# A change to a kernel

A Trainium2 kernel in raw Bass. Each change is traced through the code before it is run; then its result is given, and at the end why.

## The inputs

From the reference program:

~~~python
D_MODEL = 1024
BATCH = 1
SEQ = 512
DEPTH = 1
HEAD_DIM = 64
SWA_Q_HEADS = 8
SWA_KV_HEADS = 2
SWA_GROUP = SWA_Q_HEADS // SWA_KV_HEADS
WINDOW = 128
DIFF_HEADS = 4
DIFF_V_DIM = 2 * HEAD_DIM
SWA_WIDTH = SWA_Q_HEADS * HEAD_DIM
DIFF_WIDTH = DIFF_HEADS * DIFF_V_DIM
MIX_WIDTH = SWA_WIDTH + DIFF_WIDTH
QA_COLS = SWA_Q_HEADS * HEAD_DIM
KA_COLS = SWA_KV_HEADS * HEAD_DIM
VA_COLS = SWA_KV_HEADS * HEAD_DIM
QB_COLS = DIFF_HEADS * 2 * HEAD_DIM
KB_COLS = DIFF_HEADS * 2 * HEAD_DIM
VB_COLS = DIFF_HEADS * DIFF_V_DIM
IN_COLS = QA_COLS + KA_COLS + VA_COLS + QB_COLS + KB_COLS + VB_COLS
IN_SPLITS = (QA_COLS, QA_COLS + KA_COLS, QA_COLS + KA_COLS + VA_COLS,
             QA_COLS + KA_COLS + VA_COLS + QB_COLS,
             QA_COLS + KA_COLS + VA_COLS + QB_COLS + KB_COLS)
Q_BLOCK = 128
D_FF = 4 * D_MODEL
CONV_WIDTH = 3
EPS = 1e-6
N_HEADS = 16
ATTN_WIDTH = N_HEADS * HEAD_DIM
KV_LATENT = 128
IDX_HEADS = 8
IDX_DIM = 64
TOPK_MAX = 256
RNN_WIDTH = 1024
def setup_inputs(seed=0):
    out = dict(first_inputs(seed))
    for name, value in second_inputs(seed + 1).items():
        if name != "x":
            out[name + "_2"] = value
    return out
def setup_inputs(seed=0):
    import zlib
    import numpy as np
    out = dict(_drawn_inputs(seed))
    spreads = {}
    factors = {'diff_lq1': 8.0,
     'conv_b': 2.714,
     'norm_gain_2': 6.655,
     'b_merge_2': 37.799,
     'kv_norm_gain_2': 8.0,
     'idx_ln_gain_2': 8.0,
     'idx_ln_bias_2': 8.0,
     'conv_b_2': 24.26,
     'b_rg_a_2': 64.0,
     'b_rg_x_2': 64.0,
     'final_norm_gain_2': 31.111}
    for name, (base, spread) in spreads.items():
        noise = np.random.default_rng([zlib.crc32(name.encode()), seed]).standard_normal(out[name].shape)
        drawn = base * np.exp(spread * noise) if base else spread * noise
        out[name] = __import__('jax').numpy.asarray(drawn.astype(out[name].dtype))
    for name, factor in factors.items():
        out[name] = (out[name] * factor).astype(out[name].dtype)
    return out
~~~

## The kernel

This version passes the check below. Parts that the changes do not touch are left out, as marked.

~~~python
from contextlib import ExitStack
import concourse.bass as bass
from concourse import mybir
F32 = mybir.dt.float32
F32R = mybir.dt.float32r
I32 = mybir.dt.int32
ALU = mybir.AluOpType
ACT = mybir.ActivationFunctionType
AX_X = mybir.AxisListType.X
P = 128
S = 512
D = 1024
DC = D // P
NB = S // P
# ... lines 15 to 54 left out
def build(nc, panels, xT, cols_in, lamv_in, wi_in, rgw_in, uk_in, uv_in, outT):
    spill = nc.dram_tensor("x2_spill", (P, DC, S), F32, kind="Internal").ap()
    with ExitStack() as ctx:
        KB = 1024
        ARENA0 = 16512 + 32
        def at(name, shape, kb, dt=F32):
            size = 4
            for n in shape[1:]:
                size *= n
            assert kb * KB + size <= 207.5 * KB, (name, kb, size)
            return nc.alloc_sbuf_tensor_at(name, shape, dt, offset=ARENA0 + int(kb * KB))
# ... lines 66 to 68 left out
        XH = at("XH", [P, DC, S], 16, F32R)
        XL = at("XL", [P, DC, S], 32, F32R)
# ... lines 71 to 115 left out
        MD = at("MD", [P, 1152], 166)
# ... lines 117 to 126 left out
        KT = at("KT", [P, 2, S], 142)
        SGA = at("SGA", [P, 2, S], 146)
        VV = at("VV", [P, 2, NB, P], 187)
        NEC = at("NEC", [P, P], 204)
        SQ2 = at("SQ2", [P, DC, S], 118)
        COL = at("COL", [P, NCOLS], 196)
        EC = at("EC", [P, S], 198)
        IDN = at("IDN", [P, P], 200)
        O1024 = at("O1024", [P, P], 200.5)
# ... lines 136 to 142 stand in the diff
        PX = ctx.enter_context(nc.psum_tensor("PX", [P, 4, S], F32))
        BANKS = {"n2": [PX[:, 1, :], PX[:, 0, :], PX[:, 2, :], PG[:, 1, :], PX[:, 3, :], PG[:, 0, :]],
                 "n4": [PX[:, 0, :], PX[:, 1, :], PX[:, 2, :], PX[:, 3, :], PG[:, 0, :], PG[:, 1, :]]}
        for banks in BANKS.values():
            banks += banks[:2]
        TURN = {"n2": 0, "n4": 1}
        def col(name, k, n=1):
            return COL[:, COLS[name] + k:COLS[name] + k + n] if isinstance(k, int) else \
                COL[:, bass.ds(k + COLS[name], n)]
# ... lines 152 to 178 left out
        SSB = small(NB)
        MSV = small(NB)
        MSR = small(NB)
        RTK = small(3 * NB)
# ... lines 183 to 197 left out
        dve_step = sem("dve_step")
        named = {}
        def once(name):
            if name not in named:
                named[name] = sem(name)
            return named[name]
# ... lines 204 to 236 left out
        def _(pool):
            pool.memset(O1024[:], 1.0 / 1024).then_inc(consts, 1)
            pool.memset(IDN[:], 0.0).then_inc(consts, 1)
            pool.wait_ge(consts, 2)
            pool.affine_select(out=IDN[:], in_=IDN[:], compare_op=ALU.not_equal, fill=1.0, base=0,
# ... lines 242 to 254 left out
            for p in range(2, NPANELS):
                if LO_ON_DVE[p]:
                    continue
                s = p % 2
                pool.wait_ge(w_hi, p + 1)
                if LO_ON_DVE[p - 1]:
                    pool.wait_ge(w_lo, p)
                for q in range(4):
                    piece = slice(512 * q, 512 * q + 512)
                    ins = pool.tensor_tensor(WL[:, s].rearrange("p a b -> p (a b)")[:, piece], RAW[:, s, piece],
                                             WH[:, s].rearrange("p a b -> p (a b)")[:, piece].bitcast(F32), ALU.subtract)
# ... lines 266 to 272 stand in the diff
                order = [(m, c) for m in range(2) for c in range(DC)]
                if ready is not None:
                    order = [(m, c) for c in range(DC) for m in range(2)]
                for m, c in order:
                    if ready is not None and m == 0:
                        pe.wait_ge(ready[0], ready[1] + c + 1)
                    ms = slice(m * P, (m + 1) * P)
                    o = PG[:, 2 * s + m, :]
                    pe.matmul(o, WH[:, s, c, ms], xh[:, c, :], start=(c == 0), stop=False)
                    pe.matmul(o, WH[:, s, c, ms], xl[:, c, :], start=False, stop=False)
# ... lines 283 to 288 stand in the diff
                if piece == 0:
                    pe.wait_ge(w_lo, p + 1)
                    pe.wait_ge(evac, p - 1)
                passes = [(m, c, w, x) for m in range(2) for c in range(DC) for w, x in ((WH, XH), (WH, XL), (WL, XH))]
                for n in range(6 * piece, 6 * piece + 6):
                    m, c, w, x = passes[n]
                    mm = pe.matmul(PG[:, 2 * s + m, :], w[:, s, c, m * P:(m + 1) * P], x[:, c, :],
# ... lines 296 to 306 stand in the diff
            def mean_square(name, parts, bank=1, warm=0):
                for k, (signal, value, tile) in enumerate(parts):
                    if warm and k == 2:
                        keep_warm(8)
                    pe.wait_ge(signal, value)
                    mm = pe.matmul(PX[:, bank, :], O1024[:], tile, start=(k == 0), stop=(k == len(parts) - 1))
                mm.then_inc(once(name + "_sum"), 1)
            def keep_warm(n):
                for _ in range(n):
                    pe.matmul(PX[:, 3, 0:P], O1024[:], O1024[:], start=True, stop=True)
            def gemm_sums(name, norm, src, xh=XH, xl=XL, ready=None):
                gemm(name, xh, xl, ready)
                acc, sq = once(norm + "_acc"), once(norm + "_sq")
                mean_square(norm, [(acc, 1, src[:, 0, :]), (acc, 1, src[:, 1, :]), (sq, 4, src[:, 6, :]), (sq, 4, src[:, 7, :])],
                            warm=1)
                if name != "out2":
# ... lines 323 to 331 stand in the diff
                pe.wait_ge(w_lo, p + 1)
                if half == 0:
                    pe.wait_ge(evac, p - 2)
                for t in range(NB):
                    o = PG[:, (t + 2) % NB, :] if f else PX[:, t, :]
                    ts = slice(t * P, (t + 1) * P)
                    for c in range(4):
                        wh, wl = (w[:, p % 2].rearrange("p a b -> p (a b)")[:, c * S:(c + 1) * S] for w in (WH, WL))
                        ah, al = (a[:, q % 2, 4 * half + c, ts] for a in (AH, AL))
                        pe.matmul(o, ah, wh, start=(half == 0 and c == 0), stop=False)
                        pe.matmul(o, al, wh, start=False, stop=False)
                        mm = pe.matmul(o, ah, wl, start=False, stop=(half == 1 and c == 3))
                    if half == 1 and t < NB - 1:
                        mm.then_inc(once("dn_tile"), 1)
                mm.then_inc(panel_done, 1)
            def turn_back(norm, y, c, tiles):
                for t in tiles:
                    o = BANKS[norm][c][:, t * P:(t + 1) * P]
                    src = y[:, t, c * P:(c + 1) * P]
# ... lines 351 to 357 stand in the diff
                pe.wait_ge(once("tok_scaled"), 2 * TURN[norm] + 2)
                for c in range(4):
                    turn_back(norm, y, c, (0, 1))
                pe.wait_ge(once("tok_factor"), 4 * TURN[norm] + 3)
                for c in range(4):
                    turn_back(norm, y, c, (2,))
                turn_back(norm, y, 4, (0, 1, 2))
                last_out()
                turn_back(norm, y, 5, (0, 1, 2))
                pe.wait_ge(once("tok_factor"), 4 * TURN[norm] + 4)
                for c in range(6):
                    turn_back(norm, y, c, (3,))
            def turn_rest(norm, y, new):
                def chunk_done(c):
                    pe.wait_ge(once(new), c + 1)
                    turn_back(norm, y, 6 + c, range(NB))
                return chunk_done
# ... lines 375 to 378 left out
            def turn_values(t, bank):
                tile = 5 if t == 0 else 13 + t
                for b in range(NB):
                    mm = pe.transpose(PX[:, bank, b * P:(b + 1) * P], PROJ[:, tile, b * P:(b + 1) * P], IDN[:])
                mm.then_inc(once("v_turned"), 1)
            def fill_piece(n):
                k, piece = divmod(n, 8)
                m, quarter = divmod(piece, 4)
# ... lines 387 to 394 left out
                for c in (2 * quarter, 2 * quarter + 1):
                    for w, x in ((WH, XH), (WH, XL), (WL, XH)):
                        mm = pe.matmul(PX[:, 2, :], w[:, s, c, m * P:(m + 1) * P], x[:, c, :],
                                       start=(c == 0 and w is WH and x is XH), stop=(c == DC - 1 and w is WL))
# ... lines 399 to 404 left out
            def out_pass(o, p, t, c, c0, xh_first=False):
                s = p % 2
                wh, wl = (w[:, s].rearrange("p a b -> p (a b)")[:, (c - c0) * S:(c - c0 + 1) * S] for w in (WH, WL))
                xh, xl = (x[:, c, t * P:(t + 1) * P] for x in (XH, XL))
                pe.matmul(o, xh, wh, start=(c == c0), stop=False)
                pe.matmul(o, xl, wh, start=False, stop=False)
                return pe.matmul(o, xh, wl, start=False, stop=(c == c0 + 3))
# ... lines 412 to 456 left out
            def att_turn(w):
# ... lines 458 to 461 left out
                if w < 16:
                    for m in range(2):
                        for b in range(1 if qb == 0 else 2):
                            to = m * 256 + (P if qb == 0 else b * P)
                            mm = pe.transpose(PX[:, 0, to:to + P], PD[w % 3][:, m, b * P:(b + 1) * P], IDN[:])
                else:
                    for kb in range(qb + 1):
                        mm = pe.transpose(PX[:, 0, kb * P:(kb + 1) * P], PD[w % 3][:, 0, kb * P:(kb + 1) * P], IDN[:])
# ... lines 470 to 551 left out
            turn_all("n2", Y4, lambda: pe.wait_ge(evac, FIRST["out1"][0] + 4))
            def unit_turn(pre, src, u, qb, maps):
# ... lines 554 to 556 left out
                for m in range(maps):
                    for kb in range(qb + 1):
                        mm = pe.transpose(PX[:, m, kb * P:(kb + 1) * P], src[u % 3][:, m, kb * P:(kb + 1) * P], IDN[:])
                mm.then_inc(once(pre + "_turned"), 1)
            gemm_norm("up0", "n3", SQY, "x2_split", chunk_done=turn_rest("n2", Y4, "x2_new"))
            gemm("up1")
            for q, nxt in enumerate(["up2", "up3", None, None]):
# ... lines 564 to 566 left out
                if nxt:
                    gemm(nxt)
            turn_all("n4", F4, lambda: pe.wait_ge(evac, FIRST["dn3"][0] + 4))
            def w_idx():
                pe.wait_ge(once("wi_split"), 2)
                for c in range(DC):
                    o = PX[0:8, 0, :]
                    pe.matmul(o, WIH[:, c, :], XH[:, c, :], start=(c == 0), stop=False)
                    pe.matmul(o, WIL[:, c, :], XH[:, c, :], start=False, stop=False)
                    mm = pe.matmul(o, WIH[:, c, :], XL[:, c, :], start=False, stop=(c == DC - 1))
# ... lines 577 to 585 left out
            def turns():
                pe.wait_ge(once("wxt"), 1)
                pe.wait_ge(once("ln_x"), 1)
                for b in range(NB):
                    mm = pe.transpose(PX[:, 3, b * 8:(b + 1) * 8], WXT[0:8, b * P:(b + 1) * P], IDN[0:8, 0:8])
                mm.then_inc(once("wx_turned"), 1)
            gemm_norm("in2a", "n5", SQF, "x3_split", {1: w_idx, 2: kv_sums, 3: ln_sums, 4: turns},
                      turn_rest("n4", F4, "x3_new"))
# ... lines 594 to 606 left out
            gemm("xr")
            p0 = FIRST["rg"][0]
            pe.wait_ge(loaded_b2, 48)
            for t in range(4):
# ... lines 611 to 617 left out
                one_panel(p0 + 2 * t, p0 % 2)
                one_panel(p0 + 2 * t + 1, (p0 + 1) % 2)
            gemm("wr", RH, RL, ready=(once("rg_lo"), 0))
            def filler(u):
                k, piece = divmod(u, 8)
                m, quarter = divmod(piece, 4)
# ... lines 624 to 632 left out
                for c in (2 * quarter, 2 * quarter + 1):
                    for w, x in ((WH, XH), (WH, XL), (WL, XH)):
                        mm = pe.matmul(PX[:, 2, :], w[:, s, c, m * P:(m + 1) * P], x[:, c, :],
                                       start=(c == 0 and w is WH and x is XH), stop=(c == DC - 1 and w is WL))
# ... lines 637 to 675 left out
            one_panel(FIRST["ga"][0], FIRST["ga"][0] % 2)
# ... lines 677 to 701 left out
            for k in range(1, 4):
                one_panel(FIRST["mga"][0] + k, (FIRST["mga"][0] + k) % 2)
            gemm("ap", RH, OLO, ready=(once("o_split"), 0))
            gemm_sums("out2", "n6", GA, ready=(once("m_split"), 0))
        @block.scalar
        def _(act):
            step_ = Count(act_step)
            def hi(p, s, turn):
                act.wait_ge(raw_in[s], turn * 16 + 16)
                act.activation(WH[:, s].rearrange("p a b -> p (a b)"), RAW[:, s, :], ACT.Copy).then_inc(w_hi, 1)
# ... lines 712 to 724 left out
            def hi_squares(name, norm, dst, src):
                p0 = FIRST[name][0]
                for k in range(4):
# ... lines 728 to 731 left out
                    act.activation(dst[:, 2 * k:2 * k + 2, :], src[:, 2 * k:2 * k + 2, :], ACT.Square)\
                        .then_inc(once(norm + "_sq"), 1)
            def factor(name, dst, bank=1, count=1):
# ... lines 735 to 737 left out
                step_(act.activation(dst, PX[:, bank, :], ACT.Ln, bias=EPST))
                act.wait_ge(act_step, step_.n)
                act.activation(dst, dst, ACT.Exp, scale=-0.5).then_inc(once(name + "_r"), 1)
            def half_squares(norm, y, t, f, dump):
                act.activation(dump[:, 4 * f + t, :], y[:, t, f * S:(f + 1) * S], ACT.Square,
                               accum_out=(SSB if f else SSA)[:, t:t + 1]).then_inc(once("tok_sum"), 1)
            def token_factors(norm, y, last_out, dump, ahead):
                for t in range(NB):
                    if t < 3:
                        act.wait_ge(once("tok_y"), 3 * TURN[norm] + t + 1)
                    else:
                        act.wait_ge(*last_out)
                    half_squares(norm, y, t, 1, dump)
                    if t == 0:
                        act.wait_ge(once("tok_half"), TURN[norm] + 1)
# ... lines 753 to 761 stand in the diff
                for k in range(4):
                    act.activation(dst[:, 2 * k:2 * k + 2, :], src[:, 2 * k:2 * k + 2, :], ACT.Square)\
                        .then_inc(once(name + "_sq"), 1)
            def split(name, ready, src, cname=None, dst=XH, tiles=range(DC)):
                for c in tiles:
                    if ready is not None:
                        act.wait_ge(once(ready), c + 1)
                    if cname is None:
                        act.activation(dst[:, c, :], src[:, c, :], ACT.Copy).then_inc(once(name), 1)
                    else:
                        act.activation(dst[:, c, :], src[:, c, :], ACT.Copy, scale=col(cname, c)).then_inc(once(name), 1)
# ... lines 773 to 776 left out
            for k in range(4):
                act.wait_ge(loaded_x[k], 16)
                for c in (2 * k, 2 * k + 1):
                    act.activation(XH[:, c, :], XT[:, c, :], ACT.Copy, scale=col("attn_pre", c)).then_inc(once("x1_hi"), 1)
# ... lines 781 to 785 left out
            act.activation(SP[:, 8:16], SP[:, 0:8], ACT.Exp, scale=-1.0).then_inc(once("lru_exp"), 1)
# ... lines 787 to 790 left out
            def copy_values(t, bank):
                act.wait_ge(once("v_turned"), t + 1)
                dst = VA[:].rearrange("p a b -> p (a b)") if t == 0 else VB[:, t - 1].rearrange("p a b -> p (a b)")
                act.activation(dst, PX[:, bank, :], ACT.Copy).then_inc(once("v_copied"), 1)
            def att_exp(w):
# ... lines 796 to 798 left out
                for m in range(2):
                    ins = act.activation(PD[s][:, m, 0:n], PD[s][:, m, 0:n], ACT.Exp, bias=NM3[:, 2 * s + m:2 * s + m + 1],
                                         scale=-1.0, accum_out=DEN3[:, 2 * s + m:2 * s + m + 1])
                ins.then_inc(once("att_exp"), 1)
            def att_copy(w):
# ... lines 804 to 809 left out
                if w < 16 and qb == 0:
                    ins = act.activation(PTW[:, b, :, 0:P], turned[:, :, P:256], ACT.Copy)
                elif w < 16:
                    ins = act.activation(PTW[:, b, :, qb * 256 - P:qb * 256 + P], turned, ACT.Copy)
                else:
                    ins = act.activation(PTD[:, b, 0:qb + 1, qb * P:(qb + 1) * P],
                                         PX[:, 0, 0:(qb + 1) * P].rearrange("p (a b) -> p a b", b=P), ACT.Copy)
                ins.then_inc(once("att_copied"), 1)
            def unit_copy(pre, dst, u, qb, maps):
                act.wait_ge(once(pre + "_turned"), u + 1)
                for m in range(maps):
                    ins = act.activation(dst(m, qb), PX[:, m, 0:(qb + 1) * P].rearrange("p (a b) -> p a b", b=P), ACT.Copy)
# ... lines 822 to 826 left out
            def mix_hi(k, tiles=None):
                for c in tiles or [3 + k]:
                    act.wait_ge(once("mix_y"), c + 1)
                    act.activation(XH[:, c, :], MIX[:, c, :], ACT.Copy).then_inc(once("mix_hi"), 1)
# ... lines 831 to 860 left out
            for t in range(NB):
                if t % 2 == 0:
                    act.wait_ge(*((once("y1_out"), 1) if t == 0 else (evac, FIRST["out1"][0] + 3)))
                half_squares("n2", Y4, t, 0, SQY)
            token_factors("n2", Y4, (evac, FIRST["out1"][0] + 4), SQY, FIRST["out1"][0] + 3)
# ... lines 866 to 868 left out
            def up(q):
                p0 = FIRST[f"up{q}"][0]
                def conv0(c, k, b, p):
                    act.wait_ge(evac, p + 1)
                    for m in range(2):
                        ins = act.activation(C[:, b, m, :], U[:, b, m, :], ACT.Identity,
                                             bias=col("cb", k + 32 * m), scale=col("cw2", k + 32 * m))
                    ins.then_inc(once("conv0"), 1)
                def a_hi(c, n, b):
                    act.wait_ge(once("a_ready"), n)
                    act.activation(AH[:, q % 2, c, :] if isinstance(c, int) else
                                   AH[:, q % 2, bass.ds(c, 1), :].rearrange("p a n -> p (a n)"),
                                   Z[:, b, :], ACT.Copy).then_inc(once("a_hi"), 1)
                def tanh(n, b):
                    act.wait_ge(once("inner"), n)
                    act.activation(Z[:, b, :], Z[:, b, :], ACT.Tanh, scale=0.7978845608028654).then_inc(once("tanh"), 1)
# ... lines 885 to 911 left out
            for t in range(NB):
                if t % 2 == 0:
                    act.wait_ge(*((once("f_out"), 1) if t == 0 else (evac, p0 + 2)))
                half_squares("n4", F4, t, 0, SQF)
            hi_ahead(p0 + 2)
            token_factors("n4", F4, (evac, p0 + 4), SQF, p0 + 3)
# ... lines 918 to 923 left out
            act.activation(WIH[:], WIR[:], ACT.Copy).then_inc(once("wi_hi"), 1)
            p0 = FIRST["in2a"][0]
            for t in range(7):
# ... lines 927 to 934 left out
                if t == 3:
                    factor("ln", CSQ[:, 1, :], 2)
                    act.wait_ge(evac, p0 + 3)
                    act.activation(QIH[:], QI[:], ACT.Copy).then_inc(once("qi_hi"), 1)
                if t == 5:
                    act.wait_ge(once("ki_done"), 1)
                    act.activation(KIH[:], CKV[:, 1, :], ACT.Copy).then_inc(once("ki_hi"), 1)
# ... lines 942 to 953 left out
            def conv0(t):
                if t >= 2:
                    act.wait_ge(once("rg_ix"), t - 1)
                for m in range(2):
                    act.activation(XC[:, t % 2, m, :], XR[:, 2 * t + m, :], ACT.Identity, bias=col("rb", 2 * t + m),
                                   scale=col("rw", 24 + 2 * t + m)).then_inc(once("rg_conv0"), 1)
            def y_hi(t):
                act.wait_ge(once("rg_y"), t + 1)
                act.activation(RH[:, 2 * t:2 * t + 2, :], RGT[:, 1], ACT.Copy).then_inc(once("rg_hi"), 1)
# ... lines 963 to 969 left out
            for t in range(4):
# ... lines 971 to 977 left out
                for m in range(2):
                    step_(act.activation(r_[:, m, :], PX[:, m, :], ACT.Tanh, bias=HALF_B[:, 2 * t + m:2 * t + m + 1], scale=0.5))
                if t >= 1:
                    act.wait_ge(once("rg_lo"), 2 * t)
                for m in range(2):
                    ins = act.activation(i_[:, m, :], PX[:, 2 + m, :], ACT.Tanh,
                                         bias=HALF_B[:, 8 + 2 * t + m:8 + 2 * t + m + 1], scale=0.5)
                ins.then_inc(once("rg_ti"), 1)
                act.wait_ge(act_step, step_.n)
                for m in range(2):
                    c = slice(2 * t + m, 2 * t + m + 1)
                    ins = act.activation(a_[:, m, :], r_[:, m, :], ACT.Exp, bias=NEG_SP4[:, c], scale=NEG_SP4[:, c])
                ins.then_inc(once("rg_a"), 1)
                act.wait_ge(once("rg_a"), t + 1)
                for m in range(2):
                    c = slice(2 * t + m, 2 * t + m + 1)
                    ins = act.activation(r_[:, m, :], r_[:, m, :], ACT.Tanh, bias=POS_SP4[:, c], scale=POS_SP4[:, c])
# ... lines 995 to 999 left out
                act.activation(r_, GR[:, 2 * t:2 * t + 2, :], ACT.Tanh, scale=0.5).then_inc(once("rg_tg"), 1)
# ... lines 1001 to 1004 left out
            for t in range(4):
                for m in range(2):
                    ins = act.activation(GA[:, 2 * t + m, :], GA[:, 2 * t + m, :], ACT.Tanh,
                                         bias=HALF_M[:, 8 + 2 * t + m:9 + 2 * t + m], scale=0.5)
                ins.then_inc(once("mr_sg"), 1)
                hi_ahead(p0 + t)
            def tanh_ga(k):
                act.wait_ge(evac, FIRST["ga"][0] + k + 1)
                act.activation(SGA[:], GA[:, 2 * k:2 * k + 2, :], ACT.Tanh, scale=0.5).then_inc(once("sig_ga"), 1)
            def copy_keys(g, bank):
                act.wait_ge(once("mla_kp"), g + 1)
                act.activation(KT[:, g % 2, :], PX[:, bank, :], ACT.Copy, scale=KSC[:, g:g + 1]).then_inc(once("mla_k"), 1)
            def copy_mla_values(g, bank):
                act.wait_ge(once("mla_vp"), g + 1)
                act.activation(VV[:, g % 2].rearrange("p a b -> p (a b)"), PX[:, bank, :], ACT.Copy)\
                    .then_inc(once("mla_v"), 1)
            def mla_exp(u):
# ... lines 1022 to 1024 left out
                for m in range(2):
                    ins = act.activation(PM[s][:, m, 0:n], PM[s][:, m, 0:n], ACT.Exp,
                                         bias=NM3[:, 2 * s + m:2 * s + m + 1], scale=SLOPES_2[2 * g + m],
# ... lines 1028 to 1055 left out
            for t in range(4):
# ... lines 1057 to 1059 left out
                for m in range(2):
                    ins = act.activation(MGA[t][:, m, :], MGA[t][:, m, :], ACT.Tanh,
                                         bias=HALF_M[:, 2 * t + m:2 * t + m + 1], scale=0.5)
# ... lines 1063 to 1072 left out
        def _(dve):
            step_ = Count(dve_step)
            def link(ins):
                step_(ins)
                dve.wait_ge(dve_step, step_.n)
            def add_pairs(name, sq, last):
                for k in range(1, last + 1):
                    dve.wait_ge(once(name + "_sq"), k + 1)
                    ins = dve.tensor_tensor(sq[:, 0:2, :], sq[:, 0:2, :], sq[:, 2 * k:2 * k + 2, :], ALU.add)
                    if k < last:
                        link(ins)
                ins.then_inc(once(name + "_acc"), 1)
            def split(name, hi_name, src, cname=None, dh=XH, dl=XL, tiles=range(DC)):
                for c in tiles:
                    dve.wait_ge(once(hi_name), c + 1)
                    if cname is None:
                        ins = dve.tensor_tensor(dl[:, c, :], src[:, c, :], dh[:, c, :].bitcast(F32), ALU.subtract)
                    else:
                        ins = dve.scalar_tensor_tensor(out=dl[:, c, :], in0=src[:, c, :], scalar=col(cname, c),
# ... lines 1092 to 1100 left out
            def lo_ahead(p):
                if p + 2 < NPANELS and LO_ON_DVE[p + 2]:
                    if not LO_ON_DVE[p + 1]:
                        dve.wait_ge(w_lo, p + 2)
                    lo(p % 2, p + 3)
            def evac_sums(name, norm, sq, out):
                p0 = FIRST[name][0]
                for k in range(4):
                    dve.wait_ge(panel_done, p0 + k + 1)
                    out(k, psum_of(p0 + k), k % 2).then_inc(evac, 1)
                    lo_ahead(p0 + k)
                    if k == 2:
                        add_pairs(norm, sq, 2)
# ... lines 1114 to 1140 left out
            step_(dve.tensor_scalar(SUBLN, col("subln", 0), 1.0 - LAMBDA_INIT, None, ALU.mult))
            dve.wait_ge(loaded_lam, 16)
            for k in range(2):
                dve.tensor_tensor_reduce(out=R[:, k * HD:(k + 1) * HD], in0=LV[:, 2 * k, :], in1=LV[:, 2 * k + 1, :], scale=1.0,
                                         scalar=0.0, op0=ALU.mult, op1=ALU.add, accum_out=LDOT[:, k:k + 1])\
                    .then_inc(once("lam_dot"), 1)
            lru = col("lru", 0, 8)
            link(dve.tensor_scalar(SP[:, 0:8], lru, -1.0, None, ALU.mult))
            dve.tensor_tensor(SP[:, 0:8], SP[:, 0:8], lru, ALU.max).then_inc(once("lru_abs"), 1)
            step_(dve.tensor_scalar(NSK, col("sinks", 0, 8), -1.0, None, ALU.mult))
# ... lines 1151 to 1154 left out
            link(dve.tensor_scalar(LDOT[:, 0:1], LDOT[:, 0:1], LAMBDA_INIT, None, ALU.add))
            link(dve.tensor_tensor(LAM, LDOT[:, 0:1], LDOT[:, 1:2], ALU.subtract))
            dve.wait_ge(once("lru_exp"), 1)
            link(dve.tensor_scalar(SP[:, 0:8], SP[:, 8:16], 2.0, None, ALU.add))
            link(dve.reciprocal(SP[:, 0:8], SP[:, 0:8]))
            link(dve.tensor_tensor(SP[:, 0:8], SP[:, 0:8], SP[:, 8:16], ALU.mult))
            link(dve.tensor_tensor(SP[:, 8:16], SP[:, 0:8], SP[:, 0:8], ALU.mult))
            link(dve.tensor_scalar(SP[:, 16:24], SP[:, 8:16], 1.0 / 17, 1.0 / 15, ALU.mult, ALU.add))
            for d in (13, 11, 9, 7, 5, 3, 1):
                link(dve.tensor_tensor(SP[:, 16:24], SP[:, 16:24], SP[:, 8:16], ALU.mult))
                link(dve.tensor_scalar(SP[:, 16:24], SP[:, 16:24], 1.0 / d, None, ALU.add))
            link(dve.tensor_tensor(SP[:, 16:24], SP[:, 16:24], SP[:, 0:8], ALU.mult))
            link(dve.tensor_scalar(SP[:, 8:16], lru, -1.0, 0.0, ALU.mult, ALU.max))
            link(dve.scalar_tensor_tensor(out=SP[:, 0:8], in0=SP[:, 16:24], scalar=2.0, in1=SP[:, 8:16],
                                          op0=ALU.mult, op1=ALU.add))
            step_(dve.tensor_scalar(NEG_SP4, SP[:, 0:8], -4.0, None, ALU.mult))
            step_(dve.tensor_scalar(HALF_B, COL[:, COLS["b_rg_a"]:COLS["b_rg_a"] + 16], 0.5, None, ALU.mult))
            step_(dve.tensor_scalar(HALF_M, COL[:, COLS["b_merge"]:COLS["b_merge"] + 16], 0.5, None, ALU.mult))
            link(dve.tensor_scalar(POS_SP4, SP[:, 0:8], 4.0, None, ALU.mult))
            dve.wait_ge(once("n1_r"), 1)
            dve.wait_ge(once("q_scales"), 8)
            for k in range(3):
                dve.wait_ge(panel_done, k + 1)
                if k < 2:
                    for t in range(2):
                        ins = dve.scalar_tensor_tensor(out=PROJ[:, 2 * k + t, :], in0=PG[:, 2 * (k % 2) + t, :],
                                                       scalar=QSC[:, 2 * k + t:2 * k + t + 1], in1=R[:],
                                                       op0=ALU.mult, op1=ALU.mult)
                else:
                    ins = dve.tensor_tensor(two(PROJ, k), psum_of(k), rr(), ALU.mult)
                ins.then_inc(evac, 1)
            def att_logits(w):
# ... lines 1187 to 1194 left out
                for m in range(2):
# ... lines 1196 to 1199 left out
                    dve.tensor_tensor_reduce(out=PD[s][:, m, 0:n], in0=dist, in1=PG[:, 2 * (w % 2) + m, 0:n],
                                             scale=-slope, scalar=first, op0=ALU.add, op1=ALU.min,
                                             accum_out=NM3[:, 2 * s + m:2 * s + m + 1]).then_inc(once("att_logits"), 1)
            def att_probs(w):
# ... lines 1204 to 1206 left out
                link(dve.reciprocal(den, den))
# ... lines 1208 to 1211 left out
                else:
                    n = (qb + 1) * P
                    link(dve.tensor_scalar(RTL, den[:, 1:2], LAM, None, ALU.mult))
                    link(dve.tensor_scalar(PD[s][:, 1, 0:n], PD[s][:, 1, 0:n], RTL, None, ALU.mult))
                    ins = dve.scalar_tensor_tensor(out=PD[s][:, 0, 0:n], in0=PD[s][:, 0, 0:n], scalar=den[:, 0:1],
                                                   in1=PD[s][:, 1, 0:n], op0=ALU.mult, op1=ALU.subtract)
                ins.then_inc(once("att_probs"), 1)
            def fill1_out(k, m):
# ... lines 1220 to 1224 left out
                if 6 <= tile < 10:
                    ins = dve.scalar_tensor_tensor(out=PROJ[:, tile, :], in0=PX[:, 2, :], scalar=SCALE / SLOPES_1[2 + tile],
                                                   in1=R[:], op0=ALU.mult, op1=ALU.mult)
                else:
                    ins = dve.tensor_tensor(PROJ[:, tile, :], PX[:, 2, :], R[:], ALU.mult)
# ... lines 1230 to 1246 left out
            def mix_lo(k, tiles=None):
                for c in tiles or [3 + k]:
                    dve.wait_ge(once("mix_hi"), c + 1)
                    dve.tensor_tensor(XL[:, c, :], MIX[:, c, :], XH[:, c, :].bitcast(F32), ALU.subtract)\
# ... lines 1251 to 1274 left out
                    mix_lo(0, range(4))
                if w >= 25 and w % NB == 1:
                    mix_lo((w - 21) // NB)
            mix_scale(3)
            diff_out(3)
            mix_lo(3)
            mix_scale(4)
            mix_lo(4)
            def first_half(norm):
# ... lines 1284 to 1305 stand in the diff
                else:
# ... lines 1307 to 1316 stand in the diff
                        dve.wait_ge(once("tok_turned"), 8 * TURN[norm] + c + 1)
                        dve.scalar_tensor_tensor(out=XT[:, c, :], in0=BANKS[norm][c], scalar=col(cname, c),
                                                 in1=XT[:, c, :], op0=ALU.mult, op1=ALU.add).then_inc(once(new), 1)
                    if c >= 1:
                        k = c - 1
                        dve.wait_ge(once(hi_name), k + 1)
                        dve.scalar_tensor_tensor(out=XL[:, k, :], in0=XT[:, k, :], scalar=col(gain, k),
                                                 in1=XH[:, k, :].bitcast(F32), op0=ALU.mult, op1=ALU.subtract)\
                            .then_inc(once(lo_name), 1)
                lo_ahead(ahead)
            post("n2", "attn_post", "x2_new", "x2_hi", "x2_split", "ffn_pre", FIRST["out1"][0] + 3)
            add_pairs("n3", SQY, 3)
            dve.wait_ge(once("n3_r"), 1)
            def up(q):
# ... lines 1331 to 1334 left out
                def a_mult(n, b):
                    dve.wait_ge(once("tanh"), n)
                    link(dve.scalar_tensor_tensor(out=Z[:, b, :], in0=Z[:, b, :], scalar=1.0, in1=C[:, b, 0, :],
                                                  op0=ALU.add, op1=ALU.mult))
# ... lines 1339 to 1344 left out
                def panel(i, b, first):
# ... lines 1346 to 1355 left out
                    for m in range(2):
                        step_(dve.scalar_tensor_tensor(out=C[:, b, m, 1:], in0=U[:, b, m, 0:S - 1], scalar=col("cw1", n + 32 * m),
                                                       in1=C[:, b, m, 1:], op0=ALU.mult, op1=ALU.add))
                    dve.wait_ge(dve_step, step_.n)
                    for m in range(2):
                        step_(dve.scalar_tensor_tensor(out=C[:, b, m, 2:], in0=U[:, b, m, 0:S - 2], scalar=col("cw0", n + 32 * m),
                                                       in1=C[:, b, m, 2:], op0=ALU.mult, op1=ALU.add))
                    dve.wait_ge(dve_step, step_.n)
                    link(dve.scalar_tensor_tensor(out=Z[:, b, :], in0=C[:, b, 0, :], scalar=0.044715, in1=C[:, b, 0, :],
                                                  op0=ALU.mult, op1=ALU.mult))
                    dve.scalar_tensor_tensor(out=Z[:, b, :], in0=Z[:, b, :], scalar=1.0, in1=C[:, b, 0, :],
                                             op0=ALU.add, op1=ALU.mult).then_inc(once("inner"), 1)
# ... lines 1368 to 1371 left out
                base, per = step_.n, 12
                with dve.Fori(1, 4) as i:
                    step_.n = i * per + (base - per)
                    panel(i, 0, False)
                    panel(i, 1, False)
                step_.n = base + 3 * per
# ... lines 1378 to 1381 left out
            def down_out(q):
                p0 = FIRST[f"dn{q}"][0]
                for k in range(4):
                    f, half = divmod(k, 2)
                    if half == 1:
                        for m in range(2):
# ... lines 1388 to 1391 left out
                            src = PG[:, 2 - 2 * m:4 - 2 * m, :] if f else PX[:, 2 * m:2 * m + 2, :]
                            dst = F4[:, 2 * m:2 * m + 2, f * S:(f + 1) * S]
                            if q == 0:
                                ins = dve.tensor_scalar(dst, src, 1.0, None, ALU.mult)
                            else:
                                ins = dve.tensor_tensor(dst, src, dst, ALU.add)
                            ins.then_inc(evac, 1)
                    lo((p0 + k) % 2, p0 + k + 3)
            def down_last():
                p0 = FIRST["dn3"][0]
                for k in range(2):
                    if k == 1:
                        for m in range(2):
                            if m == 0:
                                dve.wait_ge(once("dn_tile"), 20)
                            else:
                                dve.wait_ge(panel_done, p0 + 2)
                            dst = F4[:, 2 * m:2 * m + 2, 0:S]
# ... lines 1410 to 1415 stand in the diff
                    else:
# ... lines 1417 to 1426 stand in the diff
            up(3)
            down_out(2)
            down_last()
            post("n4", "ffn_post", "x3_new", "x3_hi", "x3_split", "norm2", FIRST["dn3"][0] + 3)
            add_pairs("n5", SQF, 3)
            dve.wait_ge(once("n5_r"), 1)
            p0 = FIRST["in2a"][0]
            for t in range(7):
# ... lines 1435 to 1440 left out
                if t == 2:
# ... lines 1442 to 1446 left out
                    dve.scalar_tensor_tensor(out=KC[:], in0=PX[:, 3, :], scalar=-1.0, in1=CKV[:, 1, :],
                                             op0=ALU.mult, op1=ALU.add).then_inc(once("ln_x"), 1)
# ... lines 1449 to 1451 left out
                if t == 4:
                    dve.wait_ge(once("ln_r"), 1)
                    dve.wait_ge(once("ln_x"), 1)
                    link(dve.scalar_tensor_tensor(out=KC[:], in0=KC[:], scalar=col("ln_g", 0), in1=CSQ[:, 1, :],
                                                  op0=ALU.mult, op1=ALU.mult))
                    dve.tensor_scalar(CKV[:, 1, :], KC[:], col("ln_b", 0), None, ALU.add).then_inc(once("ki_done"), 1)
# ... lines 1458 to 1464 left out
                if t == 5:
                    dve.wait_ge(once("wx_turned"), 1)
                    link(dve.tensor_scalar(WX, PX[:, 3, 0:32], 1.0, None, ALU.mult))
            OFF = {1: 0, 2: 256, 3: 640}
            for u in range(24):
                qb, j = u // 8 + 1, u % 8
                n = (qb + 1) * P
                acc = MD[:, OFF[qb]:OFF[qb] + n]
                if j == 0:
                    link(dve.tensor_scalar(acc, EC[:, (3 - qb) * P:], 1e29, -3e38, ALU.is_ge, ALU.mult))
                dve.wait_ge(once("idx_relu"), u + 1)
                dve.scalar_tensor_tensor(out=acc, in0=RLU[:, u % 2, 0:n], scalar=WX[:, 8 * qb + j:8 * qb + j + 1],
                                         in1=acc, op0=ALU.mult, op1=ALU.add).then_inc(once("idx_acc"), 1)
                dve.wait_ge(once("idx_acc"), u + 1)
            def settled():
                dve.wait_ge(dve_step, step_.n)
                dve.memset(WORD, 0.0)
            def topk_round():
                blocks = [(M8[:, 8 * qb - 8:8 * qb], MD[:, OFF[qb]:OFF[qb] + (qb + 1) * P]) for qb in (1, 2, 3)]
                for m8, w in blocks:
                    step_(dve.max(m8, w))
                settled()
                for m8, w in blocks:
                    step_(dve.match_replace(out=w, in_to_replace=m8, in_values=w, imm_value=-3.3e38))
                settled()
            def rg_conv(t):
                xc = XC[:, t % 2]
                dve.wait_ge(once("rg_conv0"), 2 * t + 2)
                for d in (1, 2, 3):
                    for m in range(2):
                        ins = dve.scalar_tensor_tensor(out=xc[:, m, d:], in0=XR[:, 2 * t + m, 0:S - d],
                                                       scalar=col("rw", (3 - d) * 8 + 2 * t + m), in1=xc[:, m, d:],
                                                       op0=ALU.mult, op1=ALU.add)
                        step_(ins) if d < 3 else ins.then_inc(once("rg_conv"), 1)
                    if d < 3:
                        dve.wait_ge(dve_step, step_.n)
            p0 = FIRST["xr"][0]
            for t in range(4):
                dve.wait_ge(panel_done, p0 + t + 1)
                dve.tensor_tensor(two(XR, t), psum_of(p0 + t), rr(), ALU.mult).then_inc(evac, 1)
                lo_ahead(p0 + t)
# ... lines 1506 to 1519 left out
            def mr_out(t):
                dve.wait_ge(panel_done, p0 + 2 * t + 2)
                dve.tensor_tensor(two(GA, t), psum_of(p0 + 1), rr(), ALU.mult).then_inc(evac, 1)
                lo_ahead(p0 + 2 * t + 1)
            for t in range(4):
# ... lines 1525 to 1535 left out
                dve.scalar_tensor_tensor(out=i_, in0=i_, scalar=1.0, in1=xc, op0=ALU.add, op1=ALU.mult)\
                    .then_inc(once("rg_ix"), 1)
                dve.wait_ge(once("rg_a"), t + 1)
                link(dve.tensor_tensor(m_, a_, a_, ALU.mult))
                dve.wait_ge(once("rg_tanh"), t + 1)
                dve.scalar_tensor_tensor(out=m_, in0=m_, scalar=1.0, in1=r_, op0=ALU.add, op1=ALU.mult)\
# ... lines 1542 to 1545 left out
                link(dve.scalar_tensor_tensor(out=i_, in0=i_, scalar=0.5, in1=m_, op0=ALU.mult, op1=ALU.mult))
                dve.wait_ge(panel_done, p0 + 2 * t + 1)
                dve.tensor_tensor(two(GR, t), psum_of(p0), rr(), ALU.mult).then_inc(evac, 1)
                for m in range(2):
                    step_(dve.tensor_tensor_scan(out=XR[:, 2 * t + m, :], data0=a_[:, m, :], data1=i_[:, m, :],
                                                 initial=0.0, op0=ALU.mult, op1=ALU.add))
                dve.wait_ge(evac, p0 + 2 * t + 1)
                dve.wait_ge(once("rg_tg"), t + 1)
                link(dve.scalar_tensor_tensor(out=GR[:, tt, :], in0=r_, scalar=1.0, in1=GR[:, tt, :],
                                              op0=ALU.add, op1=ALU.mult))
                lo_ahead(p0 + 2 * t)
# ... lines 1557 to 1561 left out
            for t in range(4):
                dve.wait_ge(panel_done, p0 + t + 1)
                dve.wait_ge(once("mr_sg"), t + 1)
                dve.scalar_tensor_tensor(out=two(M2, t), in0=two(GA, t), scalar=1.0, in1=psum_of(p0 + t),
                                         op0=ALU.add, op1=ALU.mult).then_inc(evac, 1)
            dve.tensor_scalar(NEC[:], EC[:, 3 * P:], -1.0, None, ALU.mult).then_inc(once("md_done"), 1)
            link(dve.tensor_scalar(MD[:], MD[:], -3.2e38, -FAR, ALU.is_ge, ALU.mult))
# ... lines 1569 to 1584 left out
            def silu_ga(k):
                dve.wait_ge(once("sig_ga"), k + 1)
                dve.wait_ge(evac, FIRST["ga"][0] + k + 1)
                dve.scalar_tensor_tensor(out=two(GA, k), in0=SGA[:], scalar=1.0, in1=two(GA, k),
                                         op0=ALU.add, op1=ALU.mult).then_inc(once("silu_ga"), 1)
            def mla_logits(u):
# ... lines 1591 to 1597 left out
                for m in range(2):
                    dve.tensor_tensor_reduce(out=PM[s][:, m, 0:n], in0=dist, in1=PG[:, 2 * (u % 2) + m, 0:n],
                                             scale=1.0, scalar=-3e38, op0=ALU.add, op1=ALU.max,
# ... lines 1601 to 1604 left out
            def mla_probs(u, qb):
# ... lines 1606 to 1608 left out
                link(dve.reciprocal(den, den))
# ... lines 1610 to 1645 left out
            for t in range(4):
# ... lines 1647 to 1650 left out
                dve.scalar_tensor_tensor(out=SG[:], in0=MGA[t][:], scalar=1.0, in1=psum_of(p0 + t),
                                         op0=ALU.add, op1=ALU.mult).then_inc(evac, 1)
                dve.wait_ge(evac, p0 + t + 1)
                dve.tensor_tensor(two(M2, t), two(M2, t), SG[:], ALU.add).then_inc(once("m_ready"), 2)
# ... lines 1655 to 1660 left out
            evac_sums("out2", "n6", GA, lambda k, ps, b: dve.scalar_tensor_tensor(
                out=two(M2, k), in0=ps, scalar=0.5, in1=two(XT, k), op0=ALU.mult, op1=ALU.add))
# ... lines 1663 to 1730 left out
~~~

## The check

Each version is built for the chip and then run in the instruction-level simulator with its race detector on. The run must end, and the outputs must be finite and agree with the reference within bounds. A version can fail by a data race, a semaphore race, a deadlock, NaN or inf, wrong values, a read of memory that it has not written, or a refusal by the build. The simulator fills memory that was never written with NaN and refuses most reads of bytes that still belong to an earlier tile.

## Change 1, to the kernel above

~~~diff
--- before.py
+++ after.py
@@ -136,7 +136,7 @@
         O512 = at("O512", [P, P], 203)
         O128 = at("O128", [P, P], 203.5)
         R = at("R", [P, S], 201)
-        DG = at("DG", [P, 2, P], 180)
+        DG = at("DG", [P, NB, P], 180)
         LV = at("LV", [P, 4, HD], 205)
         SM = at("SM", [P, 240], 206)
         PG = ctx.enter_context(nc.psum_tensor("PG", [P, 4, S], F32))
@@ -266,7 +266,7 @@
                 ins.then_inc(w_lo, 1)
         @block.tensor
         def _(pe):
-            def one_panel(p, s, xh=XH, xl=XL, ready=None, chunk_done=None):
+            def one_panel(p, s, xh=XH, xl=XL, ready=None, chunk_done=None, quarter_done=None):
                 pe.wait_ge(w_lo, p + 1)
                 if not (isinstance(p, int) and p < 2):
                     pe.wait_ge(evac, p - 1)
@@ -283,6 +283,8 @@
                     mm = pe.matmul(o, WL[:, s, c, ms], xh[:, c, :], start=False, stop=(c == DC - 1))
                     if chunk_done is not None and m == 1 and c < 2:
                         chunk_done(c)
+                    if quarter_done is not None and (m, c) == (0, 3):
+                        quarter_done()
                 mm.then_inc(panel_done, 1)
             def panel_piece(p, piece):
                 s = p % 2
@@ -296,11 +298,12 @@
                                    start=(n % 24 == 0), stop=(n % 24 == 23))
                 if piece == 7:
                     mm.then_inc(panel_done, 1)
-            def gemm(name, xh=XH, xl=XL, ready=None, after={}, chunk_done=None):
+            def gemm(name, xh=XH, xl=XL, ready=None, after={}, chunk_done=None, quarter={}):
                 p0, _ = FIRST[name]
-                peeled = 1 + max([-1, *after, 0 if ready else -1, 1 if p0 == 0 else -1])
+                peeled = 1 + max([-1, *after, *quarter, 0 if ready else -1, 1 if p0 == 0 else -1])
                 for k in range(peeled):
-                    one_panel(p0 + k, (p0 + k) % 2, xh, xl, ready if k == 0 else None, chunk_done if k == 0 else None)
+                    one_panel(p0 + k, (p0 + k) % 2, xh, xl, ready if k == 0 else None, chunk_done if k == 0 else None,
+                              quarter.get(k))
                     if k in after:
                         after[k]()
                 pairs(pe, name, lambda p, k, b, i: one_panel(p, (p0 + peeled + b) % 2, xh, xl), peeled)
@@ -323,9 +326,11 @@
                     keep_warm(30)
             def gemm_norm(name, norm, src, ready, more={}, chunk_done=None):
                 acc = once(norm + "_acc")
-                gemm(name, ready=(once(ready), 0),
-                     after={0: lambda: mean_square(norm, [(acc, 1, src[:, 0, :]), (acc, 1, src[:, 1, :])]), **more},
-                     chunk_done=chunk_done)
+                sums = {0: lambda: mean_square(norm, [(acc, 1, src[:, 0, :]), (acc, 1, src[:, 1, :])])}
+                if chunk_done is None:
+                    gemm(name, ready=(once(ready), 0), after={**sums, **more})
+                else:
+                    gemm(name, ready=(once(ready), 0), after=more, chunk_done=chunk_done, quarter={1: sums[0]})
             def down_panel(q, k):
                 p = FIRST[f"dn{q}"][0] + k
                 f, half = divmod(k, 2)
@@ -351,7 +356,7 @@
                     if t < 2:
                         mm = pe.transpose(o, src, IDN[:])
                     else:
-                        mm = pe.matmul(o, src, DG[:, t - 2, :], start=True, stop=True)
+                        mm = pe.matmul(o, src, DG[:, t, :], start=True, stop=True)
                 if NB - 1 in tiles:
                     mm.then_inc(once("tok_turned"), 1)
             def turn_all(norm, y, last_out):
@@ -753,9 +758,9 @@
                     act.wait_ge(once("tok_sum"), 8 * TURN[norm] + 5 + t)
                     act.activation(MSR[:, t:t + 1], SSB[:, t:t + 1], ACT.Sqrt, bias=MSV[:, t:t + 1], scale=1.0 / 1024)\
                         .then_inc(once("tok_root"), 1)
-                    if t < 2:
-                        act.wait_ge(once("tok_factor"), 4 * TURN[norm] + t + 1)
-                        act.activation(y[:, t, :], y[:, t, :], ACT.Copy, scale=RTK[:, 3 * t + 2:3 * t + 3])\
+                    if 1 <= t < 3:
+                        act.wait_ge(once("tok_factor"), 4 * TURN[norm] + t)
+                        act.activation(y[:, t - 1, :], y[:, t - 1, :], ACT.Copy, scale=RTK[:, 3 * t - 1:3 * t])\
                             .then_inc(once("tok_scaled"), 1)
                 hi_ahead(ahead)
             def squares(name, dst, src):
@@ -1284,22 +1289,26 @@
                 dve.wait_ge(once("tok_sum"), 8 * TURN[norm] + NB)
                 dve.tensor_scalar(MSV, SSA, 1.0 / 1024, EPS, ALU.mult, ALU.add).then_inc(once("tok_half"), 1)
             def token_factor(norm, t):
-                v, r = MSV[:, t:t + 1], [RTK[:, 3 * t + k:3 * t + k + 1] for k in range(3)]
+                r = [RTK[:, 3 * t + k:3 * t + k + 1] for k in range(3)]
+                if t == 0:
+                    dve.wait_ge(once("tok_half"), TURN[norm] + 1)
+                dve.wait_ge(once("tok_sum"), 8 * TURN[norm] + NB + t + 1)
+                step_(dve.scalar_tensor_tensor(out=r[2], in0=SSB[:, t:t + 1], scalar=1.0 / 1024, in1=MSV[:, t:t + 1],
+                                               op0=ALU.mult, op1=ALU.add))
                 dve.wait_ge(once("tok_root"), 4 * TURN[norm] + t + 1)
                 link(dve.reciprocal(r[0], MSR[:, t:t + 1]))
-                link(dve.scalar_tensor_tensor(out=v, in0=SSB[:, t:t + 1], scalar=1.0 / 1024, in1=v,
-                                              op0=ALU.mult, op1=ALU.add))
-                link(dve.scalar_tensor_tensor(out=r[1], in0=r[0], scalar=v, in1=r[0], op0=ALU.mult, op1=ALU.mult))
+                link(dve.scalar_tensor_tensor(out=r[1], in0=r[0], scalar=r[2], in1=r[0], op0=ALU.mult, op1=ALU.mult))
                 link(dve.tensor_scalar(r[1], r[1], -0.5, 1.5, ALU.mult, ALU.add))
                 if t < 2:
                     dve.tensor_tensor(r[2], r[0], r[1], ALU.mult).then_inc(once("tok_factor"), 1)
                 else:
-                    dve.tensor_scalar(DG[:, t - 2, :], IDN[:], r[0], r[1], ALU.mult, ALU.mult).then_inc(once("tok_factor"), 1)
+                    dve.tensor_scalar(DG[:, t, :], IDN[:], r[0], r[1], ALU.mult, ALU.mult).then_inc(once("tok_factor"), 1)
             p = FIRST["out1"][0] + 2
             dve.wait_ge(panel_done, p + 1)
             for k in range(2):
                 dve.tensor_tensor(Y4[:, 2 * k:2 * k + 2, 0:S], PG[:, 2 * k:2 * k + 2, :], two(Y1, k), ALU.add)\
                     .then_inc(evac if k else once("y1_out"), 1)
+            lo_ahead(p)
             for t in range(NB):
                 if t < 3:
                     dve.wait_ge(once("y1_tile"), t + 1)
@@ -1307,10 +1316,12 @@
                     dve.wait_ge(panel_done, p + 2)
                 dve.tensor_tensor(Y4[:, t, S:], PX[:, (0, 2, 3)[t], :] if t < 3 else PG[:, 0, :], PROJ[:, 14 + t, :], ALU.add)\
                     .then_inc(once("tok_y") if t < 3 else evac, 1)
-                if t == 0:
+                if t == 1:
                     first_half("n2")
-                    lo_ahead(p)
-                token_factor("n2", t)
+                if t in (1, 2):
+                    token_factor("n2", t - 1)
+            token_factor("n2", 2)
+            token_factor("n2", 3)
             def post(norm, cname, new, hi_name, lo_name, gain, ahead):
                 for c in range(DC + 1):
                     if c < DC:
@@ -1410,6 +1421,7 @@
                             dve.tensor_tensor(dst, PX[:, 2 * m:2 * m + 2, :], dst, ALU.add)\
                                 .then_inc(evac if m else once("f_out"), 1 + m)
                     lo((p0 + k) % 2, p0 + k + 3)
+                lo_ahead(p0 + 2)
                 for t in range(NB):
                     if t < 3:
                         dve.wait_ge(once("dn_tile"), 22 + t)
@@ -1417,10 +1429,12 @@
                         dve.wait_ge(panel_done, p0 + 4)
                     dst = F4[:, t, S:]
                     dve.tensor_tensor(dst, PG[:, (t + 2) % NB, :], dst, ALU.add).then_inc(once("tok_y") if t < 3 else evac, 1 + t // 3)
-                    if t == 0:
+                    if t == 1:
                         first_half("n4")
-                        lo_ahead(p0 + 2)
-                    token_factor("n4", t)
+                    if t in (1, 2):
+                        token_factor("n4", t - 1)
+                token_factor("n4", 2)
+                token_factor("n4", 3)
             down_out(0)
             up(2)
             down_out(1)
~~~

### Trace

1. Hunks in order.
 - `DG` grows from `[P, 2, P]` to `[P, NB, P]` at 180: 1024 B becomes 2048 B.
 - `one_panel` takes `quarter_done`, run after `(m, c) == (0, 3)`.
 - `gemm` takes `quarter`, which enters `peeled`.
 - `gemm_norm` with a `chunk_done` moves the mean-square (PX bank 1) from after panel 0 into panel 1.
 - `turn_back` indexes `DG[:, t]`.
 - ACT scales tile t-1 one trip later.
 - `token_factor` puts its variance into `r[2]` instead of MSV and waits on `tok_half` and `tok_sum`.
 - In n2, `lo_ahead(p)` moves before the token loop, `first_half` goes to t==1 and the factors lag one tile.
 - n4 gets the same treatment.

2. DG. Writes are `DG[:, t, :]` for t = 2, 3 only, and reads are `DG[:, t, :]` under `else` (t >= 2). The names and slots agree, and slots 0 and 1 are neither written nor read. The live bytes move from 180..181 KB to 181..182 KB. Of the printed buffers, MD ends at 166+4.5 = 170.5 and VV starts at 187, so none meets them. Lines 71 to 115 and 117 to 126 are left out, so the other tenants of 181..182 cannot be named.

3. Variance in `r[2]`. Does DVE read SSB[t] before ACT has it? ACT posts four `tok_sum` for half 0, then one per tile. For n2 t=0 the wait is 0+4+0+1 = 5, and for n4 t=3 it is 8+4+3+1 = 16, the last increment. MSV comes from `first_half`, and `tok_half >= TURN+1` is met by DVE's own completion. The result is issued under `step_`, and the next `link(dve.reciprocal(...))` waits for the count including it, so the pointer scalar `r[2]` is settled before `r[1]` reads it. This matters because the Trainium skill's Vector page says the drain does not protect a same-engine pointer scalar. The final `tensor_tensor(r[2], r[0], r[1])` follows the links on `r[1]`. The highest column is 3*3+2 = 11 of 12.

4. MSV was overwritten in place before; now ACT's Sqrt and DVE both only read it. The next write is n4's `first_half`, after n2's `tok_root` waits. The value is still SSB/1024 + MSV, and the Newton step has the same form.

5. ACT scaling. At t=1: wait `tok_factor` 1, scale column 3*1-1 = 2, tile 0. At t=2: wait 2, column 5, tile 1. At t=3: none. These are the columns `token_factor(0)` and `(1)` write. n4 waits 5 and 6. The in-place write of tile 1 follows that tile's square, since `tok_sum` 5+2 was waited for first. `tok_scaled` still reaches 2 per norm, which `turn_all` wants.

6. Can the new lag deadlock?
 - n2 DVE: t=0 posts tok_y 1; t=1 posts tok_y 2, then `first_half` (tok_sum 4, from the earlier ACT loop) and tok_half.
 - ACT at t=0 had tok_y 1, waits tok_half, then posts tok_root 1. DVE's factor 0 gives tok_factor 1.
 - ACT at t=1 posts tok_root 2 before waiting tok_factor 1. DVE t=2 posts tok_y 3, then factor 1.
 - ACT at t=2 posts tok_root 3, waits tok_factor 2, then waits for the last evac.
 - DVE t=3 posts that evac before `token_factor(2)`, and `token_factor(3)` follows tok_root 4.
 No cycle exists on these semaphores. n4 runs alike, with dn_tile 22, 23, 24 and panel_done p0+4.

7. Banks for the turns. n2's outputs read PX 0, 2, 3, then PG 0. `tok_scaled` 2 needs ACT's trip t=2, hence tok_y 3, so the first three reads are complete before the PE writes any of those banks. PG 0 (c=5) sits behind `last_out()`. For n4 the reads are PG 2, 3, 0, 1: PG 0 (c=4) is behind tok_y 3, and PG 1 (c=5) behind `last_out()`.

8. The moved `lo_ahead(p0 + 2)` in n4. It rewrites WL slot p0%2, which panel p0+2 reads. Formerly `dn_tile` 22 preceded it: panel k=3's first increment, so panel k=2 was finished. Now DVE has only seen `panel_done` p0+2, which is panel k=1. Is panel p0+2 still reading? `lo` itself is left out, but it subtracts WH for the new panel, and its second argument p+3 equals the `w_hi` count of panel p+2. That hi conversion rewrites the matching WH slot, which panel p0+2 also reads. `hi_ahead` is also left out.

9. A printed pattern bears on step 8. In `down_out` and `down_last`, at k=0 (half 0), `lo((p0 + k) % 2, p0 + k + 3)` runs with no printed `panel_done` wait for panel p0, and it rewrites that panel's slot. So `lo` must obtain its order inside itself, through `w_hi` behind ACT's panel wait. With that order the early call is delayed, not racing. Nothing printed contradicts it; the body is not visible.

10. Does that delay deadlock? ACT's `hi_ahead(p0 + 2)` stands before `token_factors("n4")`, behind `f_out` and evac p0+2, both posted by DVE earlier. Panel p0+2 needs evac p0 and a w_lo already made. In n2 `panel_done` p+1 precedes the call, and the old call already preceded factor 0, so the matching hi cannot stand behind ACT's tok_factor waits. The two waits that ACT's printed half-square loop needs are posted earlier.

11. Quarter callback. up0 peels 2 panels; in2a still peels 5. In panel 1 `ready` is None, so order is m-major and (0, 3) occurs once. The matmul into PX bank 1 falls inside an open PG group. By the Trainium skill's PSUM page `first_mm` clears only its own bank, so PG's bits survive. Chunks 6 and 7 used PX 1 and 0; DVE's reads of them precede `acc`, which the mean-square waits for.

12. Could panel 1 wait on something after the sum? It needs evac p0, already met, and its own w_lo. Its hi comes from `hi_ahead(ahead)` closing `token_factors`, and its lo from `post`'s `lo_ahead` before `add_pairs`, or from Pool. `n3_r` is needed only for evacuation, which panel 1 does not require. in2a is alike: `w_idx` uses PX 0 after panel 1.

13. Weighing. Every printed count and index closes. The riskiest new access is the early `lo_ahead(p0 + 2)` write of WL, closed by the `w_hi` order that the unguarded k=0 `lo` call already depends on. Next is DG's move to 181..182 KB, whose neighbours are unseen. The forecast is that the version should pass, with a data race as the main alternative.

Verdict before the run: it passes the check (chance of passing: 82 in 100).

### Result

The version passed the check. It also gave the right result on a Trainium2 chip.

## Why change 1 passed

A near version failed with a data race:

~~~text
RaceCondition: Single-core race (core 0)
READ(SM_129) without proper synchronization with prior op WRITE(SM_129) which is DVE instruction #403, but this READ is only synchronized with DVE instructions through #401.
Prior Instruction I-7711 : DVE TensorScalarPtr wait:S[tok_sum]>=4 out=[dt.float32@SM_129_set+201:[[240, 128], [1, 4]]] in=[dt.float32@SM_129_set+193:[[240, 128], [1, 4]], 0.0009765625, 0.000001] op0=AluOpType.mult reverse0=False op1=AluOpType.add reverse1=False apply_transpose=False is_tensor_scalar_addr=False is_scalar_tensor_tensor=False is_tensor_tensor_scan=False negate_second_output=False  update:S[tok_half]++1
[cut]
~~~

From that version to this one:

~~~diff
--- before.py
+++ after.py
@@ -1291,4 +1291,6 @@
             def token_factor(norm, t):
                 r = [RTK[:, 3 * t + k:3 * t + k + 1] for k in range(3)]
+                if t == 0:
+                    dve.wait_ge(once("tok_half"), TURN[norm] + 1)
                 dve.wait_ge(once("tok_sum"), 8 * TURN[norm] + NB + t + 1)
                 step_(dve.scalar_tensor_tensor(out=r[2], in0=SSB[:, t:t + 1], scalar=1.0 / 1024, in1=MSV[:, t:t + 1],
~~~

The easiest place to break is the moved read of `MSV`. `first_half` writes it on DVE with `.then_inc(once("tok_half"), 1)` and no `link`. The next DVE instruction that uses it is `scalar_tensor_tensor(out=r[2], ..., in1=MSV[:, t:t + 1], ...)`.

In the kernel before the change, `dve.wait_ge(once("tok_root"), ...)` stood ahead of that read. ACT's Sqrt, which posts `tok_root`, comes after ACT's own wait on `tok_half`, so the write was done. The change puts the read before that wait. The new `tok_sum` wait does not replace it: at t = 0 in n2 it asks for 5, and ACT posts the fifth from `half_squares` before it waits on `tok_half`.

The added `dve.wait_ge(once("tok_half"), TURN[norm] + 1)` closes the gap. The near version lacks only that line and its `if`. The message names the write, DVE instruction #403, updating `tok_half`, and says the read is ordered only through #401. It does not print the read; likely it is this `MSV` operand. For t ≥ 1 the DVE queue has already passed the t = 0 wait.

The deciding rule comes from the message, and from the Trainium skill's Vector page: same-engine order does not make a read after a write safe.

The trace in hindsight. The forecast was right. Step 3 decided it: "`tok_half >= TURN+1` is met by DVE's own completion" is the line whose absence failed in the near version. The step gives it one clause and does not say that `tok_sum` 5 alone leaves the write open.

Step 13 ranks the early `lo_ahead(p0 + 2)` as riskiest, while the run that failed did so on `MSV`.

Step 11's "Chunks 6 and 7 used PX 1 and 0" is false for n4: `BANKS` there gives PX 0, then PX 1. Its conclusion stands.

Steps 8 to 10 and 12 rested on the left-out bodies of `lo` and `hi_ahead`; step 2 rested on unseen neighbours of `DG`. The pass settles these doubts for the checker; the chip gave the right result too.

To carry over. When a same-engine read is moved ahead of a wait on another engine, check whether that wait also ordered the reader's own earlier write, and whether each new wait's count can be reached before that write completes.
